# A change to a kernel

A Trainium2 kernel in raw Bass. Each change is traced through the code before it is run; then its result is given, and at the end why.

## The inputs

From the reference program:

~~~python
D_MODEL = 1024
BATCH = 1
SEQ = 256
DEPTH = 2
HEAD_DIM = 64
N_HEAD_SLOTS = D_MODEL // HEAD_DIM
MIX_WIDTH = N_HEAD_SLOTS * HEAD_DIM
HEADS_PER_MIXER = N_HEAD_SLOTS // 2
KV_HEADS = 2
GROUP = HEADS_PER_MIXER // KV_HEADS
HQ = HEADS_PER_MIXER * HEAD_DIM
KVW = KV_HEADS * HEAD_DIM
Q_BLOCK = 128
NSA_CMP_LEN = 32
NSA_CMP_STRIDE = 16
NSA_SEL_LEN = 64
NSA_SEL_TOP = 8
NSA_WINDOW = 512
NSA_FORCE = 1e4
SWA_WINDOW = 128
MOBA_BLOCK = 256
MOBA_TOP = 3
MOBA_Q_CHUNK = 32
REL_BUCKETS = 32
REL_MAX_DIST = 128
D_FF = ((8 * D_MODEL // 3 + 255) // 256) * 256
RMS_EPS = 1e-6
NEG = -1e30
AB_WIDTH = HQ + 6 * KVW + 3 * HEADS_PER_MIXER + HQ + 2 * KVW
CD_WIDTH = HQ + 2 * KVW + 3 * HQ
N_EVEN = (DEPTH + 1) // 2
N_ODD = DEPTH // 2
DEPTH_2 = 1
MIX_WIDTH_2 = D_MODEL
D_CONV = MIX_WIDTH_2 // 2
D_SSM = MIX_WIDTH_2 - D_CONV
CONV_HEAD_DIM = 64
CONV_HEADS = D_CONV // CONV_HEAD_DIM
CONV_WIDTH = 3
SSM_GROUP_CH = 16
SSM_GROUPS = D_SSM // SSM_GROUP_CH
SSM_STATE = 64
N_MOD = 9
def setup_inputs(seed=0):
    out = dict(first_inputs(seed))
    for name, value in second_inputs(seed + 1).items():
        if name != "x":
            out[name + "_2"] = value
    return out
def setup_inputs(seed=0):
    import zlib
    import numpy as np
    out = dict(_drawn_inputs(seed))
    spreads = {}
    factors = {'swa_sinks': 8.0,
     'b_mod_2': 3.171,
     'ffn1_norm_2': 8.0,
     'mix_norm_2': 3.829,
     'lambda_re_2': 64.0,
     'lambda_im_2': 29.6,
     'log_dt_2': 40.12,
     'ssm_b_re_2': 42.832,
     'ssm_b_im_2': 39.384,
     'ssm_c_re_2': 44.232,
     'ssm_c_im_2': 34.904,
     'glu_b_2': 56.613,
     'out_norm_conv_2': 35.513,
     'out_norm_ssm_2': 32.341,
     'ffn2_norm_2': 8.0}
    for name, (base, spread) in spreads.items():
        noise = np.random.default_rng([zlib.crc32(name.encode()), seed]).standard_normal(out[name].shape)
        drawn = base * np.exp(spread * noise) if base else spread * noise
        out[name] = __import__('jax').numpy.asarray(drawn.astype(out[name].dtype))
    for name, factor in factors.items():
        out[name] = (out[name] * factor).astype(out[name].dtype)
    return out
~~~

## The kernel

This version passes the check below. Parts that the changes do not touch are left out, as marked.

~~~python
import math
from contextlib import ExitStack
import numpy as np
import concourse.bass as bass
from concourse import mybir
NEG = -1e30
RAW, HL, AHEAD = 5, 6, 4
COLS, HALF = 2048, 1024
WORK0, NWORK = 4, 4
LNEXP = "natural_log_exp_and_others"
def small_items():
    return [("mb", 168), ("nw", 64), ("f1n", 8), ("mxn", 8), ("f2n", 8), ("fin", 8),
# ... lines 13 to 29 left out
    def ffn(tag):
        out = []
        for j in range(22):
            out.append(("w", (tag, "in", j)))
            if j >= 2 and j % 2 == 0:
                out.append(("w", (tag, "dn", (j - 2) // 2)))
        return out + [("w", (tag, "dn", 10))]
# ... lines 37 to 59 left out
    def up(self, *events, by=1):
        self.n += by
        for ev in events:
            self.value[ev] = self.n
        return self.sem, by
    def at(self, event):
        return self.sem, self.value.get(event, 1) if Tally.counting else self.value[event]
    def now(self):
        return self.sem, self.n
# ... lines 69 to 74 left out
    def wait_ge(self, sem, v):
        if v > self.met.get(id(sem), 0):
            self.met[id(sem)] = v
            self.e.wait_ge(sem, v)
class Banks:
# ... lines 80 to 83 left out
        self.idle, self.bank, self.before, self.holder = list(range(self.n)), {}, {}, {}
    def take(self, key):
        i = self.idle.pop(0)
        self.bank[key], self.before[key], self.holder[i] = i, self.holder.get(i), key
        return i
    def give(self, key):
        self.idle.append(self.bank[key])
# ... lines 91 to 128 left out
        for _ in range(n):
# ... lines 130 to 135 left out
def build(nc, xT, small, vecs, ssm, consts, firsts, WS, scratch, out):
# ... lines 137 to 139 left out
    O = mybir.AluOpType
    F = mybir.ActivationFunctionType
# ... lines 142 to 150 left out
    with ctx:
        def sb(name, shape, dt=fp32):
            return ctx.enter_context(nc.sbuf_tensor(name, shape, dt))
        def tally(name):
            return Tally(nc, ctx, name)
        PS = ctx.enter_context(nc.psum_tensor("PS", [128, 8, 512], fp32))
# ... lines 157 to 162 left out
        TMP = sb("TMP", [128, 8, 256])
        SQ = sb("SQ", [128, 8, 256])
        HH = sb("HH", [128, 8, 256], f32r)
        HLo = sb("HLo", [128, 8, 256], f32r)
# ... lines 167 to 170 left out
        means2 = sb("means2", [128, 128])
        MV = sb("MV", [128, 168])
        AV = sb("AV", [128, 8])
        GV = sb("GV", [128, 8])
# ... lines 175 to 184 stand in the diff
        P, A, D, G = tally("pe_done"), tally("act_done"), tally("dve_done"), tally("pool_done")
        IN = [tally(f"chunk{i}") for i in range(RAW)]
        SMALL, XIN, FIRST, CONST = tally("small_in"), tally("x_in"), tally("first_in"), tally("const_in")
        CIN, C2IN = tally("c_in"), tally("cond_in")
# ... lines 189 to 194 stand in the diff
        def C(n):
            o, w = co[n]
            return CN[:, o:o + w]
        def FI(n):
            return SC[:, 10752 + fo[n][0]:10752 + fo[n][0] + fo[n][1]]
        def bank(key):
            return PS[:, WORK0 + banks.bank[key], :]
        def acc_tile(n):
            return PS[:, n // 2, (n % 2) * 256:(n % 2) * 256 + 256]
# ... lines 204 to 209 left out
        def flat(a):
            return a.rearrange("p a b -> p (a b)")
# ... lines 212 to 218 left out
        FMT = SC[:, 0:3328].rearrange("p (t n) -> p t n", t=13)
# ... lines 220 to 222 left out
        DUP = SC[:, 11904:12928].rearrange("p (s g n) -> p s g n", s=2, g=2)
        sqf = flat(SQ[:, :, :])
# ... lines 225 to 230 left out
        ge = sqf[0:24, 1400:1656]
# ... lines 232 to 235 left out
        H2 = [(HH[:, k, :], HLo[:, k, :]) for k in range(8)]
# ... lines 237 to 250 left out
        stick_flat = [(SC[:, 11904:12672], SC[:, 6656:7424], SC[:, 7424:8192]),
                      (sqf[:, 0:768], sqf[:, 768:1536], flat(TMP[:, 0:3, :]))]
        stick_cube = [[x.rearrange("p (h n) -> p h n", h=2) for x in f] for f in stick_flat]
        Wv = [WVT[:, i, :] for i in range(22)]
        rr = Wv[20]
# ... lines 256 to 280 stand in the diff
            idle = [0]
            opened = set()
            def mm(o, l, r, start, stop):
                return e.matmul(o, l, r, start=start, stop=stop, skip_group_check=True)
            def freed(key):
                return D.at(("free", key)) if ("free", key) in D.value else A.at(("free", key))
            def take(key):
                i = banks.take(key)
                last = banks.before[key]
                if last is not None and last[0] != "idle":
                    w.wait_ge(*freed(last))
                return PS[:, WORK0 + i, :]
# ... lines 293 to 299 left out
            def busy(n):
                idle[0] += 1
                key = ("idle", idle[0])
                ps = take(key)
                w.wait_ge(*G.at("zeros"))
                for i in range(2 * n):
                    mm(ps[:, 0:256], zb[:, 0:128], zb, True, True)
                banks.give(key)
# ... lines 308 to 316 left out
            def mm3(o, wt, src, k, start, stop, tag):
                w.wait_ge(*A.at(("hh", tag, k)))
                mm(o, wt[0], src[0], start, False)
# ... lines 320 to 327 stand in the diff
                        wt = [x.rearrange("p (t k n) -> p t k n", t=nt // 2, k=kt) for x in weight(key, half)]
                        for k in range(kt):
                            i = mm3(ps[:, h * 256:(h + 1) * 256], [x[:, t, k, :] for x in wt], src[k], k,
                                    h == 0 and k == 0, k == kt - 1, tag)
                        evs = [used(key, half)] if nt == 2 or h == 1 else []
                        i.then_inc(*P.up(("lin", key, pr), *evs))
                    banks.give((key, pr))
            def linear_tm(o, key, half, ks, wt, start, stop):
# ... lines 336 to 342 left out
                i.then_inc(*P.up(("lin", key, half), used(key, half)))
# ... lines 344 to 367 left out
            def total(ps, k, n, tag, first, last):
                w.wait_ge(*(G if ("total", tag, k) in G.value else D).at(("total", tag, k)))
                x = mm(ps[:, 0:256], means[:, :] if n == 1024 else means2[:, :], SQ[:, k, :], first, last)
                if last:
                    x.then_inc(*P.up(("sum", tag)))
# ... lines 373 to 395 left out
            def ffn(tag, slow):
# ... lines 397 to 409 left out
                for j in range(22):
# ... lines 411 to 413 left out
                    if j == 0:
                        wt.append([x.rearrange("p (k n) -> p k n", k=8) for x in weight(key, 1)])
                        turns = [(g, k) for k in range(8) for g in range(2)]
# ... lines 417 to 598 left out
            def stick_scores(g):
                for i in range(2):
                    hs = slice(i * 64, i * 64 + 64)
                    q, kk = FMT[hs, 4 + g, :], FMT[hs, 8 + g, :]
# ... lines 603 to 629 left out
            drain("cd", CD)
            linear_out("cdo")
# ... lines 632 to 692 stand in the diff
                for k in ks:
# ... lines 694 to 700 stand in the diff
            for k in (0, 2):
# ... lines 702 to 710 stand in the diff
            add_gated("end", 160)
            banks.give(("xs", "end"))
        def act(e):
            w = Waits(e)
            walk = Walk(plan, units, where, order)
            def fn(o, a, f, **k):
                return e.activation(o, a, f, **k)
            def high(us):
                for j, h in us:
                    if plan[j][0] == "w":
# ... lines 721 to 724 left out
                        fn(HI[:, s % HL, :], raw_half(j, h), F.Copy).then_inc(*A.up(("hi", s)))
            def use(key, half):
                high(walk.weight(key, half))
                walk.done(key, half)
# ... lines 729 to 746 left out
            def evacuate(key, dst, ev):
                w.wait_ge(*P.at(("lin", key, 0)))
                fn(dst, bank((key, 0)), F.Copy).then_inc(*A.up(("free", (key, 0)), ev))
# ... lines 750 to 763 left out
            def squares(tag, src, ready, n=8, SQ=SQ):
                for k in range(n):
                    w.wait_ge(*ready(k))
                    fn(SQ[:, k, :], src(k), F.Square).then_inc(*A.up(("sq", tag, k)))
# ... lines 768 to 780 left out
            def ffn(tag, slow):
# ... lines 782 to 923 left out
            def stick_scores(g):
                zf, af, lf = stick_flat[g % 2]
# ... lines 926 to 931 left out
            def stick_sums(g):
                zf, af, lf = stick_flat[g % 2]
# ... lines 934 to 949 left out
            add_normed("f1", "cdo", 64)
            w.wait_ge(*C2IN.at("cond"))
            fn(CB[:, :], CB[:, :], F.Silu).then_inc(*A.up("cact"))
# ... lines 953 to 971 stand in the diff
                evacuate(("in2", n), flat(U[:, 2 * n:2 * n + 2, :]), "u" if n else "u0")
            for n in range(6):
# ... lines 974 to 993 stand in the diff
                for h in range(2):
                    j = 2 * pr + h
# ... lines 996 to 1002 stand in the diff
            for j in range(4):
                w.wait_ge(*D.at(("yn", j)))
# ... lines 1005 to 1011 stand in the diff
            modulate("f3", 144, 152)
            ffn("f3", lambda j: None)
            add_gated("end", 160)
            root("end", 0)
        def dve(e):
# ... lines 1017 to 1037 left out
            def use(key, half):
                low(walk.weight(key, half))
                walk.done(key, half)
# ... lines 1041 to 1045 left out
                e.scalar_tensor_tensor(q, ps[:, 0:256], 1e-6, r, O.add, O.mult).then_inc(*D.up(("free", ("xs", tag))))
# ... lines 1047 to 1074 left out
            def total(tag, k, SQ=SQ):
                w.wait_ge(*A.at(("sq", tag, k + 1)))
                e.tensor_tensor(SQ[:, k, :], SQ[:, k, :], SQ[:, k + 1, :], O.add).then_inc(*D.up(("total", tag, k)))
# ... lines 1078 to 1198 left out
            def cmp_windows(s):
                w.wait_ge(*DUPED.at("in"))
                for hp in range(2):
                    rows = slice(hp * 64, hp * 64 + 64)
                    src = DUP[rows, s, 0, :]
# ... lines 1204 to 1210 left out
                e.scalar_tensor_tensor(s3, bank(("cs", qt))[:, 0:8 * nk].rearrange("p (h k) -> p h k", h=8), 0.125,
                                       BI[:, 0:8, bo:bo + 16 * (nk - 1) + 1:16], O.mult, O.add) \
# ... lines 1213 to 1251 left out
            def ts(o, a, x, y, f, g=None, ev=()):
                w.wait_ge(*D.now())
                if g is None:
                    e.tensor_scalar(o, a, x, None, f).then_inc(*D.up(*ev))
                else:
                    e.tensor_scalar(o, a, x, y, f, g).then_inc(*D.up(*ev))
# ... lines 1258 to 1260 left out
            def tt(o, a, b, f, ev=()):
                w.wait_ge(*D.now())
                e.tensor_tensor(o, a, b, f).then_inc(*D.up(*ev))
            def exp_exact(o, x):
# ... lines 1265 to 1276 left out
                w.wait_ge(*D.now())
                yield e.tensor_scalar(kint[:, :], kint[:, :], 23, None, O.logical_shift_left).then_inc(*D.up())
                yield tt(o, x3, kint[:, :].bitcast(fp32), O.mult)
            def rates():
# ... lines 1281 to 1288 left out
                yield ts(r_, th, 3.1415925, -3.1415925, O.min, O.max, ev=["angle"])
                w.wait_ge(*A.at("abs"))
                yield ts(c1, c1, -0.5, math.pi / 2, O.mult, O.add, ev=["cosarg"])
                yield tt(cs, s1, s1, O.mult)
# ... lines 1293 to 1301 stand in the diff
                w.wait_ge(*D.now())
                yield e.reciprocal(d1, d1).then_inc(*D.up())
                yield tt(qr, nr, S("lre"), O.mult)
                yield tt(d2, ni, S("lim"), O.mult)
# ... lines 1306 to 1325 left out
            def stick_sums(g):
                (zf, af, lf), zm = stick_flat[g % 2], stick_cube[g % 2][0]
                w.wait_ge(*A.at(("sl", g)))
                e.scalar_tensor_tensor(lf, zf, 0.0, af, O.max, O.add).then_inc(*D.up(("sf", g)))
                for i in range(2):
                    w.wait_ge(*P.at(("sc", g, i)))
                    e.tensor_tensor(zm[:, i, :], zm[:, i, :], bank(("sc", g, i))[:, 0:384], O.add) \
                        .then_inc(*D.up(("free", ("sc", g, i)), ("sz", g, i)))
# ... lines 1334 to 1342 left out
            for i in range(4):
                out_parts("cdo", i)
# ... lines 1345 to 1457 stand in the diff
            r = root("ssmy", 1)
            for j in range(4):
                e.scalar_tensor_tensor(Y[:, j, :], Y[:, j, :], S("ons")[:, j:j + 1], r, O.mult, O.mult) \
# ... lines 1461 to 1467 stand in the diff
            modulate("f3", 144, 152, S("f2n"))
            ffn("f3", iter(()))
# ... lines 1470 to 1474 left out
        def pool(e):
            w = Waits(e)
            def totals(tag):
                for k in (0, 2):
                    w.wait_ge(*A.at(("sq", tag, k + 1)))
                    e.tensor_tensor(SQ[:, k, :], SQ[:, k, :], SQ[:, k + 1, :], O.add) \
                        .then_inc(*G.up(("total", tag, k)))
# ... lines 1482 to 1488 left out
            def skewed(hh):
                skh = bass.AP(scratch.tensor, hh * 8 * 384, [[1, 128], [384, 8], [1, 256]])
                e.dma_start(BR.rearrange("p (h n) -> p h n", h=8), skh).then_inc(*SKEW.up(hh, by=16))
            e.memset(zeros[:, :], 0.0).then_inc(*G.up("zeros"))
            e.memset(means[:, :], 1.0 / 1024).then_inc(*G.up())
            e.memset(means2[:, :], 1.0 / 512).then_inc(*G.up())
            e.memset(eps[:, 0:1], 1e-6).then_inc(*G.up())
            e.memset(nones[:, :], -1.0).then_inc(*G.up("consts"))
            for q in range(2):
                w.wait_ge(*A.at(("free", ("tab", q))))
                e.dma_start(scratch[8 * q:8 * q + 8, :], vbs[q]).then_inc(*TABOUT.up(q, by=16))
# ... lines 1500 to 1504 left out
            add_normed("cd")
            w.wait_ge(*D.at(("col", 95)))
# ... lines 1507 to 1518 stand in the diff
                return e.tensor_tensor(o, a, b, f).then_inc(*G.up(*ev))
            def double(n):
                g3 = G0[:, 0:16 * n].rearrange("p (i t) -> p i t", i=16)
                prb, pib = [q.unsqueeze(2).to_broadcast([128, 16, n]) for q in (pr, pi)]
# ... lines 1523 to 1528 left out
            def square(x, y, o, p):
                tt(a1, x, x, O.mult)
                tt(a2, y, y, O.mult)
                tt(p, x, y, O.mult)
# ... lines 1533 to 1579 stand in the diff
            w = Waits(e)
            e.dma_start(CB[:, :], vecs[0:1, :].to_broadcast([128, 1024])).then_inc(*CIN.up("c", by=16))
            e.dma_start(SM[:, :], small).then_inc(*SMALL.up("in", by=16))
            for j, p in enumerate(plan):
                if j >= RAW:
                    kind, key = plan[j - RAW]
                    if kind == "mod":
                        w.wait_ge(*D.at(("col", 2 * key + 1)))
# ... lines 1588 to 1591 left out
                e.dma_start(rawt[:, j % RAW, :], WS[j]).then_inc(*IN[j % RAW].up(j, by=16))
            w.wait_ge(*D.at("result"))
            e.dma_start(out, TMP[:, :, :]).then_inc(*OUT.up("all", by=16))
# ... lines 1595 to 1606 left out
        def _(e):
            pe(e)
        @block.scalar
        def _(e):
            act(e)
        @block.vector
        def _(e):
            dve(e)
        @block.gpsimd
        def _(e):
            pool(e)
        @block.sync
        def _(e):
# ... lines 1620 to 1648 left out
def kernel(**inputs):
# ... lines 1650 to 1653 left out
    def col(v):
# ... lines 1655 to 1680 left out
    for j, (kind, key) in enumerate(plan):
# ... lines 1682 to 1685 left out
        elif key[0] in ("ab", "cd", "in2"):
# ... lines 1687 to 1689 left out
        elif key[0] in ("abo", "cdo", "o2"):
# ... lines 1691 to 1747 left out
~~~

## The check

Each version is built for the chip and then run in the instruction-level simulator with its race detector on. The run must end, and the outputs must be finite and agree with the reference within bounds. A version can fail by a data race, a semaphore race, a deadlock, NaN or inf, wrong values, a read of memory that it has not written, or a refusal by the build. The simulator fills memory that was never written with NaN and refuses most reads of bytes that still belong to an earlier tile.

## Change 1, to the kernel above

~~~diff
--- before.py
+++ after.py
@@ -175,10 +175,9 @@
         CB = sb("CB", [128, 1024])
         WVT = sb("WVT", [128, 22, 16])
         RS = sb("RS", [128, 4, 256])
-        HF = sb("HF", [128, 2, 256])
         HDH = sb("HDH", [128, 3, 256], f32r)
         HDL = sb("HDL", [128, 3, 256], f32r)
-        SIL = sb("SIL", [128, 2, 256])
+        FB = sb("FB", [128, 1024])
         SC = sb("SC", [128, 13312])
         eps = sb("eps", [128, 2])
         kint = sb("kint", [128, 16], i32)
@@ -189,6 +188,7 @@
         TABOUT, SKEW, DUPED, SSMIN, OUT = (tally("tab_out"), tally("skewed"), tally("doubled"), tally("ssm_in"),
                                            tally("out_done"))
         banks = Banks(NWORK)
+        HF, SIL = [FB[:, o:o + 512].rearrange("p (a n) -> p a n", a=2) for o in (0, 512)]
         def S(n):
             o, w = so[n]
             return SM[:, o:o + w]
@@ -256,25 +256,29 @@
         dt_, th, n_, r_, s1, c1, cs, sn = Wv[0:8]
         x1, x2, x3 = Wv[8:11]
         nr, ni, d1, d2, qr, qi = Wv[10:16]
-        turns = {32: Wv[0:2], 64: Wv[2:4], 128: Wv[4:6]}
-        TB = SC[:, 0:8192].rearrange("p (i c t) -> p i c t", i=16, c=2)
+        turn32, rho = Wv[0:2], Wv[2]
+        ar, ai = Wv[21], ni
+        tmpf = flat(TMP[:, :, :])
+        def states(x):
+            return x.rearrange("p (c i n) -> p c i n", c=2, i=16)
+        TB = SC[:, 0:2048].rearrange("p (i c t) -> p i c t", i=16, c=2)
         TR, TI = TB[:, :, 0, :], TB[:, :, 1, :]
-        BT = SC[:, 8192:9216].rearrange("p (c u s) -> p c u s", c=2, u=4)
-        CRE, CIM = SC[:, 9216:9728], SC[:, 9728:10240]
-        BB = SC[:, 10240:11264].rearrange("p (c n) -> p c n", c=2)
-        B2 = SC[:, 11264:11776]
-        BRI = SC[:, 11776:12800]
-        G0 = SC[:, 10240:12288]
-        U = SC[:, 10240:11264].rearrange("p (t n) -> p t n", t=4)
-        Z = SC[:, 11264:12288].rearrange("p (t n) -> p t n", t=4)
-        GE = SC[:, 12288:13312].rearrange("p (t n) -> p t n", t=4)
+        RA = SC[:, 2048:3072].rearrange("p (i t) -> p i t", i=16)
+        G0 = SC[:, 2048:2560]
+        CRAW = states(SC[:, 2048:3072])
+        BT = SC[:, 3072:7168].rearrange("p (c l u s) -> p c l u s", c=2, l=4, u=4)
+        CL = SC[:, 7168:11264].rearrange("p (c i l n) -> p c i l n", c=2, i=16, l=4)
+        KT = SC[:, 11264:13312].rearrange("p (u l n) -> p u l n", u=4, l=4)
+        BRAW = SC[:, 12288:13312]
+        BBF = [SC[:, 11264:12288], sqf[:, 0:1024], sqf[:, 1024:2048], sqf[:, 0:1024]]
+        BB = [states(x) for x in BBF]
+        U = FB.rearrange("p (t n) -> p t n", t=4)
+        Z = PS[:, 2:4, :].rearrange("p b (t n) -> p (b t) n", t=2)
+        GE = SQ[:, 4:8, :]
+        G2 = [(HDH[:, k, :], HDL[:, k, :]) for k in range(3)] + [H2[7]]
         CY, Y = TMP[:, 0:4, :], TMP[:, 4:8, :]
-        CNEG = flat(HF[:, :, :])
-        def v_slot(i):
-            return [sqf[:, (i % 2) * 1024 + q * 256:(i % 2) * 1024 + (q + 1) * 256] for q in range(4)]
-        def x_slot(i):
-            x = flat(Y) if i % 2 == 0 else flat(GE)
-            return [x[:, q * 256:(q + 1) * 256] for q in range(4)]
+        HS = [x.rearrange("p (c i t) -> p c i t", c=2, i=4)
+              for x in (tmpf[:, 1024:1536], tmpf[:, 1536:2048], sqf[:, 1536:2048], flat(RS[:, 0:2, :]))]
         def pe(e):
             w = Waits(e)
             walk = Walk(plan, units, where, order)
@@ -320,8 +324,8 @@
                 mm(o, wt[1], src[0], False, False)
                 w.wait_ge(*D.at(("hlo", tag, k)))
                 return mm(o, wt[0], src[1], False, stop)
-            def linear_fm(key, src, tag, kt, nt):
-                for pr in range(nt // 2):
+            def linear_fm(key, src, tag, kt, nt, prs=None):
+                for pr in prs or range(nt // 2):
                     ps = take((key, pr))
                     for h in range(2):
                         half, t = (2 * pr + h) * 2 // nt, (2 * pr + h) % (nt // 2)
@@ -632,61 +636,78 @@
             add_normed("f1", 64)
             modulate("f1", 80)
             def turn(j):
-                if j in (2, 3):
-                    ps = take(("turn", j - 2))
-                    w.wait_ge(*G.at("bb"))
+                if j in (5, 6, 9, 10, 13, 14, 17, 18):
+                    n, c = (j - 5) // 4, (j - 5) % 4
+                    ps = take(("turn", n, c))
+                    w.wait_ge(*D.at(("bb", n)))
                     for u in range(4):
-                        x = e.transpose(ps[:, u * 128:(u + 1) * 128], BB[:, j - 2, u * 128:(u + 1) * 128], C("ident"))
-                    x.then_inc(*P.up(("turn", j - 2)))
-                    banks.give(("turn", j - 2))
+                        x = e.transpose(ps[:, u * 128:(u + 1) * 128],
+                                        BBF[n][:, c * 512 + u * 128:c * 512 + (u + 1) * 128], C("ident"))
+                    x.then_inc(*P.up(("turn", n, c)))
+                    banks.give(("turn", n, c))
+            def lags(j):
+                if j == 11:
+                    ps = take("kk")
+                    w.wait_ge(*D.at(("cl", 2)))
+                    for i in range(16):
+                        o = ps[32 * (i % 4):32 * (i % 4) + 32, i // 4 * 96:i // 4 * 96 + 96]
+                        for c in range(2):
+                            x = mm(o, BB[0][:, c, i, :], CL[:, c, i, 0:3, :], i < 4 and c == 0, c == 1)
+                    x.then_inc(*P.up("kk"))
+                    banks.give("kk")
             ffn("f1", turn)
             add_normed("f2", 88)
             modulate("f2", 104)
-            ffn("f2", lambda j: None)
+            ffn("f2", lags)
             add_gated("in2", 112)
             modulate("in2", 128)
-            def drive(i):
-                ut, rows = i // 4, slice(32 * (i % 4), 32 * (i % 4) + 32)
-                ps = take(("drive", i))
+            def drive(b):
+                ps = take(("drive", b)).rearrange("p (u c t) -> p u c t", u=4, c=2)
+                rows = slice(32 * b, 32 * b + 32)
                 w.wait_ge(*A.at("u"))
-                mm(ps[:, 0:256], BT[rows, 0, ut, :], U[rows, ut, :], True, True)
-                mm(ps[:, 256:512], BT[rows, 1, ut, :], U[rows, ut, :], False, True).then_inc(*P.up(("drive", i)))
-                banks.give(("drive", i))
-            def emit(i):
-                ut, rows, col = i // 4, slice(32 * (i % 4), 32 * (i % 4) + 32), slice(i * 32, i * 32 + 32)
-                oo = PS[rows, ut // 2, (ut % 2) * 256:(ut % 2) * 256 + 256]
-                xs = x_slot(i)
-                w.wait_ge(*G.at(("xp", i)))
-                w.wait_ge(*D.at(("xd", i)))
-                w.wait_ge(*SSMIN.at("c"))
-                mm(oo, CRE[:, col], xs[0], ut % 2 == 0, False)
-                mm(oo, CRE[:, col], xs[1], False, False)
-                mm(oo, CNEG[:, col], xs[3], False, False)
-                mm(oo, CIM[:, col], xs[2], False, True).then_inc(*P.up(("emit", i)))
-            def wave(n):
-                for i in (2 * n - 4, 2 * n - 3):
-                    if 0 <= i < 16:
-                        emit(i)
-                for i in (2 * n, 2 * n + 1):
-                    if i < 16:
-                        drive(i)
-            for n in range(2):
+                for u in range(4):
+                    for c in range(2):
+                        for n in range(4):
+                            t = U[rows, u, 4 - n:253 - n:4] if n else U[rows, u, 0:256:4]
+                            x = mm(ps[:, u, c, min(n, 1):64], BT[rows, c, n, u, :], t, u == 0 and c == 0 and n == 0, n == 3)
+                x.then_inc(*P.up(("drive", b)))
+                banks.give(("drive", b))
+            def near(u):
+                o4, u4 = [x.rearrange("p (m j) -> p m j", j=4) for x in (acc_tile(u), U[:, u, :])]
+                w.wait_ge(*D.at("kt"))
+                w.wait_ge(*A.at("u" if u > 1 else "u0"))
+                mm(o4[:, :, 1:4], KT[:, u, 0, :], u4[:, :, 1:4], u % 2 == 0, False)
+                mm(o4[:, :, 0:1], KT[:, u, 3, :], u4[:, :, 0:1], False, False)
+                mm(o4[:, :, 2:4], KT[:, u, 1, :], u4[:, :, 1:3], False, False)
+                mm(o4[:, :, 3:4], KT[:, u, 2, :], u4[:, :, 1:2], False, False)
+            def emit(b):
+                w.wait_ge(*D.at(("h", b)))
+                for u in range(4):
+                    for n in range(4):
+                        for c in range(2):
+                            k = u % 2 * 256 + n
+                            x = mm(PS[32 * b:32 * b + 32, u // 2, k:k + 253:4], CL[:, c, 4 * u + b, n, :],
+                                   HS[b][:, c, u, :], False, c == 1)
+                x.then_inc(*P.up(("emit", b)))
+            for n in range(8):
                 linear_fm(("in2", n), H2, "in2", 8, 2)
-            wave(0)
-            for n in range(6):
-                linear_fm(("in2", 2 + n), H2, "in2", 8, 2)
-                wave(n + 1)
+                if n in (1, 2):
+                    near(2 * n - 2)
+                    near(2 * n - 1)
+                    drive(2 * n - 2)
+                    drive(2 * n - 1)
+                if n in (4, 5):
+                    emit(n - 4)
+                if n in (5, 6):
+                    emit(n - 3)
+            linear_fm(("glu", 0), G2, "glu", 4, 4, [0])
             ps = take(("xs", "conv"))
-            wave(7)
             for k in (0, 2):
                 w.wait_ge(*D.at(("total", "conv", k)))
-                x = mm(ps[:, 0:256], means2[:, :], Z[:, k, :], k == 0, k == 2)
+                x = mm(ps[:, 0:256], means2[:, :], SQ[:, k, :], k == 0, k == 2)
             x.then_inc(*P.up(("sum", "conv")))
             banks.give(("xs", "conv"))
-            wave(8)
-            wave(9)
-            busy(12)
-            linear_fm(("glu", 0), H2[4:8], "glu", 4, 4)
+            linear_fm(("glu", 0), G2, "glu", 4, 4, [1])
             def out2(n, ks):
                 key = ("o2", n // 2)
                 wt = [x.rearrange("p (k n) -> p k n", k=8) for x in split(key, n % 2)]
@@ -694,7 +715,7 @@
                     i = mm3(acc_tile(n), [x[:, k, :] for x in wt], H2[k], k, n % 2 == 0 and k == 0, k == 7, "o2")
                 if ks[-1] == 7:
                     i.then_inc(*P.up(("acc", "o2", n), used(key, n % 2)))
-            for n in range(4):
+            for n in range(6):
                 weight(("o2", n // 2), n % 2)
                 out2(n, range(4))
             ps = take(("xs", "ssmy"))
@@ -702,9 +723,9 @@
                 total(ps, k, 512, "ssmy", k == 0, k == 2)
             banks.give(("xs", "ssmy"))
             for n in range(8):
-                if n > 3:
+                if n > 5:
                     weight(("o2", n // 2), n % 2)
-                out2(n, range(4, 8) if n < 4 else range(8))
+                out2(n, range(4, 8) if n < 6 else range(8))
             add_gated("f3", 136)
             modulate("f3", 152)
             ffn("f3", lambda j: None)
@@ -953,19 +974,29 @@
             e.preload_act_table_set(LNEXP)
             modulate("f1", 72, 80)
             def turn(j):
-                if j in (2, 3):
-                    w.wait_ge(*P.at(("turn", j - 2)))
-                    fn(BT[:, j - 2].rearrange("p u s -> p (u s)"), bank(("turn", j - 2)), F.Copy) \
-                        .then_inc(*A.up(("free", ("turn", j - 2))))
+                if j in (5, 6, 9, 10, 13, 14, 17, 18):
+                    n, c = (j - 5) // 4, (j - 5) % 4
+                    w.wait_ge(*P.at(("turn", n, c)))
+                    fn(BT[:, c, n].rearrange("p u s -> p (u s)"), bank(("turn", n, c)), F.Copy) \
+                        .then_inc(*A.up(("free", ("turn", n, c)), "bt"))
+            def lags(j):
+                if j == 0:
+                    w.wait_ge(*SSMIN.at("c"))
+                    fn(CL[:, 0, :, 0, :], CRAW[:, 0], F.Copy).then_inc(*A.up())
+                    fn(CL[:, 1, :, 0, :], CRAW[:, 1], F.Copy, scale=-1.0).then_inc(*A.up("c0"))
+                if j == 12:
+                    w.wait_ge(*P.at("kk"))
+                    w.wait_ge(*G.at("kt0"))
+                    for b in range(4):
+                        rows = slice(32 * b, 32 * b + 32)
+                        fn(KT[rows, :, 0:3, rows], bank("kk")[rows, 0:384].rearrange("p (u l n) -> p u l n", u=4, l=3),
+                           F.Copy).then_inc(*A.up(("free", "kk"), "kk"))
             ffn("f1", turn)
             add_normed("f2", "f1", 88)
             modulate("f2", 96, 104)
-            ffn("f2", lambda j: None)
+            ffn("f2", lags)
             add_gated("in2", 112)
             modulate("in2", 120, 128)
-            w.wait_ge(*SSMIN.at("c"))
-            fn(CNEG, CIM, F.Copy, scale=-1.0).then_inc(*A.up("cneg"))
-            w.wait_ge(*D.at("tables"))
             for n in range(2):
                 use(("in2", n), 0)
                 use(("in2", n), 1)
@@ -974,20 +1005,23 @@
                 use(("in2", 2 + n), 0)
                 use(("in2", 2 + n), 1)
                 if n < 2:
-                    evacuate(("in2", 2 + n), flat(Z[:, 2 * n:2 * n + 2, :]), ("c", n))
-            squares("conv", lambda j: CY[:, j, :], lambda j: D.at("conv"), n=4, SQ=Z)
+                    evacuate(("in2", 2 + n), flat(CY[:, 2 * n:2 * n + 2, :]), ("c", n))
+            e.preload_act_table_set("gelu_apprx_tanh_and_others")
+            w.wait_ge(*P.at(("emit", 3)))
+            for j in range(4):
+                fn(GE[:, j, :], acc_tile(j), F.Gelu_apprx_tanh).then_inc(*A.up(("ge", j)))
+            for j in range(4):
+                w.wait_ge(*A.at(("ge", j)))
+                if j == 3:
+                    w.wait_ge(*P.at(("lin", ("in2", 7), 0)))
+                fn(G2[j][0], GE[:, j, :], F.Copy).then_inc(*A.up(("hh", "glu", j)))
+            e.preload_act_table_set(LNEXP)
+            squares("conv", lambda j: CY[:, j, :], lambda j: D.at("conv"), n=4)
             root("conv", 0)
+            e.preload_act_table_set("sigmoid_and_others")
             for j in (0, 2):
                 w.wait_ge(*D.at(("cy", j + 1)))
                 parts("o2", j, CY[:, j:j + 2, :])
-            e.preload_act_table_set("gelu_apprx_tanh_and_others")
-            for j in range(4):
-                w.wait_ge(*D.at(("y", j)))
-                fn(GE[:, j, :], Y[:, j, :], F.Gelu_apprx_tanh).then_inc(*A.up(("ge", j)))
-            for j in range(4):
-                w.wait_ge(*A.at(("ge", j)))
-                fn(HH[:, 4 + j, :], GE[:, j, :], F.Copy).then_inc(*A.up(("hh", "glu", j)))
-            e.preload_act_table_set("sigmoid_and_others")
             for pr in range(2):
                 use(("glu", 0), pr)
                 w.wait_ge(*P.at(("lin", ("glu", 0), pr)))
@@ -996,7 +1030,7 @@
                     fn(Y[:, j, :], bank((("glu", 0), pr))[:, h * 256:(h + 1) * 256], F.Sigmoid,
                        bias=S("glub")[:, j:j + 1]).then_inc(*A.up(("sig", j), ("free", (("glu", 0), pr))))
             e.preload_act_table_set(LNEXP)
-            for n in range(4):
+            for n in range(6):
                 high(walk.weight(("o2", n // 2), n % 2))
             squares("ssmy", lambda j: Y[:, j, :], lambda j: D.at(("gl", j)), n=4)
             root("ssmy", 1)
@@ -1005,7 +1039,7 @@
                 w.wait_ge(*P.at(("lin", ("glu", 0), 1)))
                 parts("o2", 4 + j, Y[:, j:j + 1, :], n=1)
             for n in range(8):
-                if n > 3:
+                if n > 5:
                     high(walk.weight(("o2", n // 2), n % 2))
                 walk.done(("o2", n // 2), n % 2)
             add_gated("f3", 136)
@@ -1293,9 +1327,11 @@
                 yield ts(cs, cs, -2.0, 1.0, O.mult, O.add)
                 w.wait_ge(*A.at("cos"))
                 yield stt(sn, s1, 2.0, c1, O.mult, O.mult)
-                yield tt(nr, rr, cs, O.mult)
-                yield ts(nr, nr, 1.0, None, O.subtract)
+                yield tt(ar, rr, cs, O.mult)
+                yield ts(nr, ar, 1.0, None, O.subtract)
                 yield tt(ni, rr, sn, O.mult)
+                yield tt(rho, rr, rr, O.mult)
+                yield tt(rho, rho, rho, O.mult, ev=["rho"])
                 yield tt(d1, S("lre"), S("lre"), O.mult)
                 yield tt(d2, S("lim"), S("lim"), O.mult)
                 yield tt(d1, d1, d2, O.add)
@@ -1345,113 +1381,124 @@
             linear_out("cdo")
             add_normed("f1", 64, S("nw")[:, 40:48])
             modulate("f1", 72, 80, S("nw")[:, 48:56])
-            def powers():
-                for _ in range(20):
-                    yield
+            def times(o, x, qr, qi, turn, ev):
+                t1, t2 = [states(tmpf[:, o:o + 1024]) for o in (0, 1024)]
+                qrb, qib = [q.unsqueeze(1).unsqueeze(3).to_broadcast([128, 2, 16, 32]) for q in (qr, qi)]
+                yield tt(t1, x, qrb, O.mult)
+                yield tt(t2, x, qib, O.mult)
+                yield tt(o[:, 0], t1[:, 0], t2[:, 1], O.subtract if turn > 0 else O.add)
+                yield tt(o[:, 1], t1[:, 1], t2[:, 0], O.add if turn > 0 else O.subtract, ev=ev)
+            def inputs():
+                w.wait_ge(*SSMIN.at("b"))
+                yield from times(BB[0], states(BRAW), qr, qi, 1, [("bb", 0)])
+                for n in (1, 2, 3):
+                    if n == 3:
+                        w.wait_ge(*P.at(("turn", 1, 1)))
+                    yield from times(BB[n], BB[n - 1], ar, ai, 1, [("bb", n)])
                 w.wait_ge(*G.at(("powers", 32)))
                 w.wait_ge(*G.at("turns"))
-                for n in (32, 64, 128):
-                    m = min(16, 1024 // n)
-                    for i in range(0, 16, m):
-                        g3 = G0[:, 0:m * n].rearrange("p (i t) -> p i t", i=m)
-                        prb, pib = [q[:, i:i + m].unsqueeze(2).to_broadcast([128, m, n]) for q in turns[n]]
-                        tr, ti = TR[:, i:i + m, :], TI[:, i:i + m, :]
-                        yield tt(tr[:, :, n:2 * n], tr[:, :, 0:n], prb, O.mult)
-                        yield tt(g3, ti[:, :, 0:n], pib, O.mult)
-                        yield tt(tr[:, :, n:2 * n], tr[:, :, n:2 * n], g3, O.subtract)
-                        yield tt(ti[:, :, n:2 * n], ti[:, :, 0:n], prb, O.mult)
-                        yield tt(g3, tr[:, :, 0:n], pib, O.mult)
-                        yield tt(ti[:, :, n:2 * n], ti[:, :, n:2 * n], g3, O.add, ev=["tables"])
-            ffn("f1", powers(), 2)
+                g3 = G0.rearrange("p (i t) -> p i t", i=16)
+                prb, pib = [q.unsqueeze(2).to_broadcast([128, 16, 32]) for q in turn32]
+                yield tt(TR[:, :, 32:64], TR[:, :, 0:32], prb, O.mult)
+                yield tt(g3, TI[:, :, 0:32], pib, O.mult)
+                yield tt(TR[:, :, 32:64], TR[:, :, 32:64], g3, O.subtract)
+                yield tt(TI[:, :, 32:64], TI[:, :, 0:32], prb, O.mult)
+                yield tt(g3, TR[:, :, 0:32], pib, O.mult)
+                yield tt(TI[:, :, 32:64], TI[:, :, 32:64], g3, O.add, ev=["tables"])
+            def outputs():
+                yield
+                w.wait_ge(*A.at("c0"))
+                for n in (1, 2, 3):
+                    yield from times(CL[:, :, :, n, :], CL[:, :, :, n - 1, :], ar, ai, -1, [("cl", n)])
+                yield
+                yield
+                w.wait_ge(*A.at("kk"))
+                for u in range(4):
+                    yield e.tensor_scalar(KT[:, u, 3, :], C("ident"), S("ssmd")[:, u:u + 1], None, O.mult) \
+                        .then_inc(*D.up())
+                yield tt(KT[:, :, 0, :], KT[:, :, 0, :], KT[:, :, 3, :], O.add, ev=["kt"])
+            ffn("f1", inputs(), 1)
             add_normed("f2", 88, S("nw")[:, 56:64])
             modulate("f2", 96, 104, S("f1n"))
-            ffn("f2", iter(()))
+            ffn("f2", outputs(), 1)
             add_gated("in2", "f2", 112, 0.5)
             modulate("in2", 120, 128, S("mxn"))
             cv = S("conv").rearrange("p (k t) -> p k t", k=3)
-            def drive(i):
-                ps, m = bank(("drive", i)), v_slot(i)
-                both = sqf[:, (i % 2) * 1024:(i % 2) * 1024 + 512]
-                w.wait_ge(*P.at(("drive", i)))
-                w.wait_ge(*D.at("tables"))
-                if i > 1:
-                    w.wait_ge(*G.at(("xp", i - 2)))
-                    w.wait_ge(*D.at(("xd", i - 2)))
-                e.tensor_tensor(both, ps, TB[:, i].rearrange("p c t -> p (c t)"), O.mult).then_inc(*D.up())
-                e.tensor_tensor(m[2], ps[:, 256:512], TR[:, i, :], O.mult).then_inc(*D.up())
-                e.tensor_tensor(m[3], ps[:, 0:256], TI[:, i, :], O.mult) \
-                    .then_inc(*D.up(("v", i), ("free", ("drive", i))))
-            def scan(i):
-                m, xs = v_slot(i), x_slot(i)
-                ra = rr[:, i:i + 1].to_broadcast([128, 256])
-                w.wait_ge(*G.at(("v", i)))
-                e.tensor_tensor_scan(m[1], ra, m[0], 0.0, O.mult, O.add).then_inc(*D.up())
-                e.tensor_tensor_scan(m[3], ra, m[2], 0.0, O.mult, O.add).then_inc(*D.up(("scan", i)))
-                w.wait_ge(*D.now())
-                if i > 1:
-                    w.wait_ge(*P.at(("emit", i - 2)))
-                e.tensor_tensor(xs[0], TR[:, i, :], m[1], O.mult).then_inc(*D.up())
-                e.tensor_tensor(xs[3], TI[:, i, :], m[1], O.mult).then_inc(*D.up(("xd", i)))
-            def wave(n):
-                for i in (2 * n - 2, 2 * n - 1):
-                    if 0 <= i < 16:
-                        scan(i)
-                for i in (2 * n, 2 * n + 1):
-                    if i < 16:
-                        drive(i)
-            for n in range(2):
+            def scan(b4):
+                ps, t = bank(("drive", b4)).rearrange("p (i c t) -> p i c t", i=4, c=2), TB[:, b4:16:4]
+                af, bf, vf = sqf[:, 0:512], sqf[:, 512:1024], sqf[:, 1024:1536]
+                a, b = [x.rearrange("p (i c t) -> p i c t", i=4, c=2) for x in (af, bf)]
+                g, v = [x.rearrange("p (c i t) -> p c i t", c=2, i=4) for x in (af, vf)]
+                ra = RA[:, 4 * b4:4 * b4 + 4, :].rearrange("p i t -> p (i t)")
+                h = HS[b4]
+                w.wait_ge(*P.at(("drive", b4)))
+                w.wait_ge(*D.now())
+                e.tensor_tensor(a, ps, t, O.mult).then_inc(*D.up())
+                e.tensor_tensor(b[:, :, 0, :], ps[:, :, 0, :], t[:, :, 1, :], O.mult).then_inc(*D.up())
+                e.tensor_tensor(b[:, :, 1, :], ps[:, :, 1, :], t[:, :, 0, :], O.mult) \
+                    .then_inc(*D.up(("free", ("drive", b4))))
+                w.wait_ge(*D.now())
+                e.tensor_tensor(v[:, 0], a[:, :, 0, :], a[:, :, 1, :], O.add).then_inc(*D.up())
+                e.tensor_tensor(v[:, 1], b[:, :, 0, :], b[:, :, 1, :], O.subtract).then_inc(*D.up())
+                w.wait_ge(*D.now())
+                w.wait_ge(*G.at("ra"))
+                for c in range(2):
+                    e.tensor_tensor_scan(af[:, c * 256:c * 256 + 256], ra, vf[:, c * 256:c * 256 + 256], 0.0,
+                                         O.mult, O.add).then_inc(*D.up())
+                w.wait_ge(*D.now())
+                for c in range(2):
+                    e.tensor_tensor(b[:, :, c, :], t[:, :, c, :], g[:, c], O.mult).then_inc(*D.up())
+                    e.tensor_tensor(v[:, c], t[:, :, 1 - c, :], g[:, c], O.mult).then_inc(*D.up())
+                w.wait_ge(*D.now())
+                e.tensor_tensor(h[:, 0], b[:, :, 0, :], b[:, :, 1, :], O.add).then_inc(*D.up())
+                e.tensor_tensor(h[:, 1], v[:, 0], v[:, 1], O.subtract).then_inc(*D.up(("h", b4)))
+            def conv(c, key):
+                z, x = [flat(y[:, 2 * c:2 * c + 2, :]) for y in (Z, CY)]
+                w.wait_ge(*P.at(("lin", key, 0)))
+                w.wait_ge(*A.at(("c", c)))
+                e.tensor_tensor(z, x, bank((key, 0)), O.mult).then_inc(*D.up(("free", (key, 0))))
+                w.wait_ge(*D.now())
+                for j in (2 * c, 2 * c + 1):
+                    e.tensor_scalar(CY[:, j, :], Z[:, j, :], cv[:, 2, j:j + 1], None, O.mult).then_inc(*D.up())
+                    w.wait_ge(*D.now())
+                    e.scalar_tensor_tensor(CY[:, j, 1:256], Z[:, j, 0:255], cv[:, 1, j:j + 1], CY[:, j, 1:256],
+                                           O.mult, O.add).then_inc(*D.up())
+                    w.wait_ge(*D.now())
+                    e.scalar_tensor_tensor(CY[:, j, 2:256], Z[:, j, 0:254], cv[:, 0, j:j + 1], CY[:, j, 2:256],
+                                           O.mult, O.add).then_inc(*D.up())
+            def gated(c, key):
+                y = flat(CY[:, 2 * c:2 * c + 2, :])
+                w.wait_ge(*P.at(("lin", key, 0)))
+                w.wait_ge(*D.now())
+                e.tensor_tensor(y, y, bank((key, 0)), O.mult).then_inc(*D.up("conv", ("free", (key, 0))))
+            for n in range(8):
                 use(("in2", n), 0)
                 use(("in2", n), 1)
-            wave(0)
-            for n in range(6):
-                key = ("in2", 2 + n)
-                use(key, 0)
-                use(key, 1)
-                c = n % 2
-                if n in (2, 3):
-                    z = flat(Z[:, 2 * c:2 * c + 2, :])
-                    w.wait_ge(*P.at(("lin", key, 0)))
-                    w.wait_ge(*A.at(("c", c)))
-                    e.tensor_tensor(z, z, bank((key, 0)), O.mult).then_inc(*D.up(("free", (key, 0))))
-                    w.wait_ge(*D.now())
-                    for j in (2 * c, 2 * c + 1):
-                        e.tensor_scalar(CY[:, j, :], Z[:, j, :], cv[:, 2, j:j + 1], None, O.mult).then_inc(*D.up())
-                        w.wait_ge(*D.now())
-                        e.scalar_tensor_tensor(CY[:, j, 1:256], Z[:, j, 0:255], cv[:, 1, j:j + 1], CY[:, j, 1:256],
-                                               O.mult, O.add).then_inc(*D.up())
-                        w.wait_ge(*D.now())
-                        e.scalar_tensor_tensor(CY[:, j, 2:256], Z[:, j, 0:254], cv[:, 0, j:j + 1], CY[:, j, 2:256],
-                                               O.mult, O.add).then_inc(*D.up())
+                if 0 < n < 5:
+                    scan(n - 1)
                 if n in (4, 5):
-                    y = flat(CY[:, 2 * c:2 * c + 2, :])
-                    w.wait_ge(*P.at(("lin", key, 0)))
-                    w.wait_ge(*D.now())
-                    e.tensor_tensor(y, y, bank((key, 0)), O.mult).then_inc(*D.up("conv", ("free", (key, 0))))
-                wave(n + 1)
-            wave(7)
-            total("conv", 0, Z)
-            total("conv", 2, Z)
+                    conv(n - 4, ("in2", n))
+                if n == 6:
+                    gated(0, ("in2", 6))
+            for j in range(4):
+                w.wait_ge(*A.at(("hh", "glu", j)))
+                e.tensor_tensor(G2[j][1], GE[:, j, :], G2[j][0].bitcast(fp32), O.subtract) \
+                    .then_inc(*D.up(("hlo", "glu", j)))
+            gated(1, ("in2", 7))
+            total("conv", 0)
+            total("conv", 2)
             r = root("conv", 0)
-            wave(8)
             for j in range(4):
                 e.scalar_tensor_tensor(CY[:, j, :], CY[:, j, :], S("onc")[:, j:j + 1], r, O.mult, O.mult) \
                     .then_inc(*D.up(("cy", j)))
                 if j % 2:
                     parts("o2", j - 1, CY[:, j - 1:j + 1, :])
-            for j in range(4):
-                w.wait_ge(*P.at(("emit", 15)))
-                e.scalar_tensor_tensor(Y[:, j, :], U[:, j, :], S("ssmd")[:, j:j + 1], acc_tile(j), O.mult, O.add) \
-                    .then_inc(*D.up(("y", j)))
-            for j in range(4):
-                w.wait_ge(*A.at(("hh", "glu", j)))
-                e.tensor_tensor(HLo[:, 4 + j, :], GE[:, j, :], HH[:, 4 + j, :].bitcast(fp32), O.subtract) \
-                    .then_inc(*D.up(("hlo", "glu", j)))
             for pr in range(2):
                 use(("glu", 0), pr)
                 for j in (2 * pr, 2 * pr + 1):
                     w.wait_ge(*A.at(("sig", j)))
                     e.tensor_tensor(Y[:, j, :], Y[:, j, :], GE[:, j, :], O.mult).then_inc(*D.up(("gl", j)))
-            for n in range(4):
+            for n in range(6):
                 low(walk.weight(("o2", n // 2), n % 2))
             for k in (0, 2):
                 total("ssmy", k)
@@ -1461,7 +1508,7 @@
                     .then_inc(*D.up(("yn", j)))
                 parts("o2", 4 + j, Y[:, j:j + 1, :], n=1)
             for n in range(8):
-                if n > 3:
+                if n > 5:
                     low(walk.weight(("o2", n // 2), n % 2))
                 walk.done(("o2", n // 2), n % 2)
             add_gated("f3", "o2", 136, 1.0)
@@ -1507,12 +1554,7 @@
             e.dma_start(CB[:, :], vecs[1:2, :].to_broadcast([128, 1024])).then_inc(*C2IN.up("cond", by=16))
             add_normed("f1")
             w.wait_ge(*D.at(("x", "f1", 7)))
-            e.dma_start(SC[:, 9216:10240], ssm[:, 1024:2048]).then_inc(*SSMIN.up("c", by=16))
-            e.dma_start(BRI, ssm[:, 0:1024]).then_inc(*SSMIN.up("b", by=16))
-            br, bi = [BRI[:, c * 512:c * 512 + 512].rearrange("p (i n) -> p i n", i=16) for c in range(2)]
-            bb = [BB[:, c, :].rearrange("p (i n) -> p i n", i=16) for c in range(2)]
-            b2 = B2.rearrange("p (i n) -> p i n", i=16)
-            qrb, qib = [q.unsqueeze(2).to_broadcast([128, 16, 32]) for q in (qr, qi)]
+            e.dma_start(BRAW, ssm[:, 0:1024]).then_inc(*SSMIN.up("b", by=16))
             pr, pi, a1, a2 = Wv[16:20]
             def tt(o, a, b, f, ev=()):
                 w.wait_ge(*G.now())
@@ -1533,47 +1575,29 @@
                 w.wait_ge(*G.now())
                 e.tensor_scalar(p, p, 2.0, None, O.mult).then_inc(*G.up())
                 tt(o, a1, a2, O.subtract, ev=["turns"])
-            w.wait_ge(*SSMIN.at("b"))
             w.wait_ge(*D.at("rates"))
-            tt(bb[0], br, qrb, O.mult)
-            tt(b2, bi, qib, O.mult)
-            tt(BB[:, 0, :], BB[:, 0, :], B2, O.subtract)
-            tt(bb[1], bi, qrb, O.mult)
-            tt(b2, br, qib, O.mult)
-            tt(BB[:, 1, :], BB[:, 1, :], B2, O.add, ev=["bb"])
+            w.wait_ge(*D.at(("hlo", "f1", 7)))
             e.memset(TR[:, :, 0:1], 1.0).then_inc(*G.up())
             e.memset(TI[:, :, 0:1], 0.0).then_inc(*G.up())
             e.tensor_copy(pr, cs).then_inc(*G.up())
             e.tensor_copy(pi, sn).then_inc(*G.up())
-            w.wait_ge(*P.at(("turn", 1)))
+            square(pr, pi, pr, pi)
+            square(pr, pi, pr, pi)
             for n in (1, 2, 4, 8, 16):
                 double(n)
-                square(pr, pi, *(turns[32] if n == 16 else (pr, pi)))
-            square(*turns[32], *turns[64])
-            square(*turns[64], *turns[128])
+                square(pr, pi, *(turn32 if n == 16 else (pr, pi)))
+            w.wait_ge(*D.at("tables"))
+            e.dma_start(SC[:, 2048:3072], ssm[:, 1024:2048]).then_inc(*SSMIN.up("c", by=16))
             add_normed("f2")
+            w.wait_ge(*A.at("c0"))
+            w.wait_ge(*D.at("rho"))
+            for b in range(4):
+                e.tensor_copy(RA[:, 4 * b:4 * b + 4, :], rho[:, b:16:4].unsqueeze(2).to_broadcast([128, 4, 64]))                     .then_inc(*G.up())
+            w.wait_ge(*G.now())
+            e.memset(RA[:, :, 0:1], 0.0).then_inc(*G.up("ra"))
+            w.wait_ge(*P.at("kk"))
+            e.memset(KT, 0.0).then_inc(*G.up("kt0"))
             add_gated("in2")
-            def drive(i):
-                m = v_slot(i)
-                w.wait_ge(*D.at(("v", i)))
-                e.tensor_tensor(m[0], m[0], m[1], O.add).then_inc(*G.up())
-                e.tensor_tensor(m[2], m[3], m[2], O.subtract).then_inc(*G.up(("v", i)))
-            def scan(i):
-                m, xs = v_slot(i), x_slot(i)
-                w.wait_ge(*D.at(("scan", i)))
-                if i > 1:
-                    w.wait_ge(*P.at(("emit", i - 2)))
-                e.tensor_tensor(xs[1], TI[:, i, :], m[3], O.mult).then_inc(*G.up())
-                e.tensor_tensor(xs[2], TR[:, i, :], m[3], O.mult).then_inc(*G.up(("xp", i)))
-            def wave(n):
-                for i in (2 * n - 2, 2 * n - 1):
-                    if 0 <= i < 16:
-                        scan(i)
-                for i in (2 * n, 2 * n + 1):
-                    if i < 16:
-                        drive(i)
-            for n in range(9):
-                wave(n)
             add_gated("f3")
             add_gated("end")
         def sp(e):
~~~

### Trace

1. Hunks in order.
   - `HF`/`SIL` become views of `FB` (1024 floats, same bytes).
   - The `SC` map is redrawn: `TB` 0:2048, `RA`/`G0`/`CRAW` from 2048, `BT` 3072:7168, `CL` 7168:11264, `KT` 11264:13312 over `BB[0]` and `BRAW`. `Z` moves to PSUM banks 2-3, `GE` to `SQ[:, 4:8]`, and `HS` to pieces of `TMP`, `SQ` and `RS`.
   - `linear_fm` gains `prs`.
   - PE: eight transposes, `lags`, and new `drive`, `near`, `emit`; six early `o2` halves.
   - ACT: `bt`, `c0` and `kk` copies; Gelu reads `acc_tile` directly.
   - DVE: `rho`, `times`, `inputs`, `outputs`, and four scans of 2x256.

2. Do the algebra and shapes hold? `BB[n]` is B·a^n. `drive` with n=0 reads `0:256:4`, 64 columns. For n=3 it reads `1:250:4`, 63 columns, into `1:64`. State m is thus the state at time 4m. `emit` at offset n applies `CL[n]` = C·a^n. CL holds (Cr, -Ci), and `turn=-1` gives x0·ar + x1·ai and x1·ar - x0·ai, the correct product. `near` adds lag 0 for j=1..3, lag 1 for j=2,3 and lag 2 for j=3. The j=0 column gets only D (`KT[3]`), because the state already contains u[4m]. Nothing is counted twice.

3. Scan signs: v0 = dr·cos + di·sin and v1 = dr·sin - di·cos, which is minus the imaginary part. Then h0 = cos·g0 + sin·g1 and h1 = sin·g0 - cos·g1, the right rotation back. `square` runs twice before doubling, so the table step is 4 angles; `rho` is rr^4. `RA[:, :, 0:1]` = 0 restarts each 64-long segment, and `rho[:, b:16:4]` matches `TB[:, b4:16:4]`.

4. PSUM written-bits. `drive` has start only at u=c=n=0. The Trainium skill's PSUM page says that clears the whole bank over the written quadrants, and later non-start writes overwrite where the bit is clear. For n=0 each (u,c) strip is overwritten, then 1:64 accumulates. In `kk`, i=0..3 with c=0 start four different quadrants, and i=4..15 use new columns. In `near`, u=0 and u=2 start banks 0 and 1, while tile 1 finds clear bits. `emit` has no start and adds to columns that `near` filled. All consistent.

5. `SC` reuse. Could the DMA into 2048:3072 hit `G0`? It waits `D.at("tables")`, which is after DVE's last `G0` use, and DVE had waited `turns` from pool. `RA` is written after `A.at("c0")`, the last read of `CRAW`. `KT` is cleared after `P.at("kk")`, and PE's transposes of `BB[0]` precede that. DVE's reads of `BRAW` and `BB[0]` precede `tables`, which pool had waited. ACT fills the blocks after `kt0`; DVE writes `KT[3]` after `A.at("kk")`; PE waits `kt`.

6. Temporaries. `BBF[3]` reuses `BBF[1]`: `w.wait_ge(*P.at(("turn", 1, 1)))` covers both turns of `BB[1]`, and `times` into `BB[2]` is earlier on DVE with `D.now()` waits. `times` uses all of `TMP` during both FFNs. The FFN bodies are left out; the visible modulate results live in `HH`/`HLo`.

7. Generator lengths. The old one gave 20+24 = 44 yields at 2 per j over 22 j. The new `inputs` gives 16+6 = 22 at rate 1, an exact fit. `outputs` gives 1+12+2+4+1 = 20. `bb0` arrives at j=3 before the turn at 5, and `bb3` at j=15 before 17. `cl2` at j=8 precedes `lags` at 11, and DVE's `kk` wait falls at j=15 after ACT's j=12. No circle there. `rates` gains two yields; its driver is left out.

8. Work banks from in2 0, labelled b0..b3: in2_0 b0, in2_1 b1, drive0 b2, drive1 b3, in2_2 b0, drive2 b1, drive3 b2 (waits scan0), in2_3 b3 (scan1), in2_4 b0, in2_5 b1 (scan2), in2_6 b2 (scan3), in2_7 b3 (ACT's evacuation), glu0 b0 (conv0), conv sum b1 (conv1), glu1 b2 (gated0). DVE does scan3 and conv0 at n=4, conv1 at 5 and gated0 at 6. Each wait points backwards.

9. Could glu 0 wait on ACT for ever? ACT's `root("conv", 0)` needs the conv sum, which PE issues after glu 0, while ACT's `use(("glu", 0), 0)` comes later still. Glu 0's weights must therefore be split ahead, by the end of `use(("in2", 7), 1)`. With `AHEAD` = 4, the two following units are glu 0 and 1. `Walk` is left out, so this is the barest spot. Six early `o2` halves fill exactly `HL` = 6 slots, the last needing glu 1's slot, which is free by then. Half 6 needs half 0's second pass, which PE issues before it.

10. State slots. `HS[2]` is `sqf[1536:2048]`, under `GE`; ACT writes GE after `P.at(("emit", 3))`, and matmuls complete in order. `HS[3]` is `RS[:, 0:2]`, rewritten by root conv after the same wait. `HS[0]` and `HS[1]` lie under `Y`, written after glu's matmuls. `CY` uses `TMP[0:4]`, disjoint from them. Conv squares take `SQ[0:4]` after `D.at("conv")`, past the scans.

11. Same-engine order: `scan` begins with `D.now()`, which covers the previous scan's reads of `af` and `bf`. Each stage of it is preceded by another wait, and `conv` waits between its dependent steps. No stale read was found.

12. `G2[3]` is `H2[7]`: ACT waits `P.at(("lin", ("in2", 7), 0))` at j=3, and DVE waits that hh event. `drive` reads `BT` with only `A.at("u")`, which is a later count on the same tally as `bt`. `near(0)` and `near(1)` wait `u0`, and tiles 2 and 3 wait `u`.

13. PSUM `Z`: DVE products take one PSUM input each and write fp32. PE touches banks 0-1 and the work banks meanwhile. `out2(4)` writes bank 2 only after hh of o2, hence after conv. ACT's Gelu on banks 0-1 follows emit 3, and the next PE write there follows glu. No bank collision. The three-free-dimension operands of `times` fit three 3-D patterns. `SSMIN` b and c are now separated by `tables`.

14. Weighing: no fault follows from the printed lines. The riskiest new access is GE over `HS[2]`, closed by `P.at(("emit", 3))`. What remains is the unseen weight look-ahead and the driver of `rates`. The forecast is a pass.

Verdict before the run: it passes the check (chance of passing: 77 in 100).

### Result

The version passed the check. It also gave the right result on a Trainium2 chip.

## Why change 1 passed

A near version failed with a data race:

~~~text
RaceCondition: Single-core race (core 0)
WRITE(HH) without proper synchronization with prior op READ(HH) which is PE instruction #7362, but this WRITE is only synchronized with PE instructions through #7348.
Prior Instruction I-7889 :  PE Matmult out=[dt.float32@PS_set+2560:[[4096, 128], [1, 256]]] in=[dt.float32r@HH_set+1024:[[2048, 128], [1, 256]], dt.float32r@LO_set+4608:[[6144, 128], [1, 128]]] start_tensor_calc=False stop_tensor_calc=False tile_size=(128, 128) tile_position=(0, 0) 
[cut]
~~~

From that version to this one:

~~~diff
--- before.py
+++ after.py
@@ -276,4 +276,5 @@
         Z = PS[:, 2:4, :].rearrange("p b (t n) -> p (b t) n", t=2)
         GE = SQ[:, 4:8, :]
+        G2 = [(HDH[:, k, :], HDL[:, k, :]) for k in range(3)] + [H2[7]]
         CY, Y = TMP[:, 0:4, :], TMP[:, 4:8, :]
         HS = [x.rearrange("p (c i t) -> p c i t", c=2, i=4)
@@ -700,5 +701,5 @@
                 if n in (5, 6):
                     emit(n - 3)
-            linear_fm(("glu", 0), H2[4:8], "glu", 4, 4, [0])
+            linear_fm(("glu", 0), G2, "glu", 4, 4, [0])
             ps = take(("xs", "conv"))
             for k in (0, 2):
@@ -707,5 +708,5 @@
             x.then_inc(*P.up(("sum", "conv")))
             banks.give(("xs", "conv"))
-            linear_fm(("glu", 0), H2[4:8], "glu", 4, 4, [1])
+            linear_fm(("glu", 0), G2, "glu", 4, 4, [1])
             def out2(n, ks):
                 key = ("o2", n // 2)
@@ -1012,5 +1013,7 @@
             for j in range(4):
                 w.wait_ge(*A.at(("ge", j)))
-                fn(HH[:, 4 + j, :], GE[:, j, :], F.Copy).then_inc(*A.up(("hh", "glu", j)))
+                if j == 3:
+                    w.wait_ge(*P.at(("lin", ("in2", 7), 0)))
+                fn(G2[j][0], GE[:, j, :], F.Copy).then_inc(*A.up(("hh", "glu", j)))
             e.preload_act_table_set(LNEXP)
             squares("conv", lambda j: CY[:, j, :], lambda j: D.at("conv"), n=4)
@@ -1480,5 +1483,5 @@
             for j in range(4):
                 w.wait_ge(*A.at(("hh", "glu", j)))
-                e.tensor_tensor(HLo[:, 4 + j, :], GE[:, j, :], HH[:, 4 + j, :].bitcast(fp32), O.subtract) \
+                e.tensor_tensor(G2[j][1], GE[:, j, :], G2[j][0].bitcast(fp32), O.subtract) \
                     .then_inc(*D.up(("hlo", "glu", j)))
             gated(1, ("in2", 7))
~~~

`emit(3)` is issued right after projection ("in2", 6), so `w.wait_ge(*P.at(("emit", 3)))` lets ACT proceed while ("in2", 7) may still be reading every `H2` slot. In the near version ACT then wrote `HH[:, 4 + j, :]`.

The message fits: the read at `HH_set+1024` is `HH[:, 4, :]`, since 4 x 256 = 1024, with a `LO` weight. PE was ordered only through #7348. `mm3` issues three matmuls per k, so the second one at k = 4, the `wt[1]` one, is the 14th of ("in2", 7). 7348 + 14 = 7362 if #7348 is the last matmul of `emit(3)`. The pair is therefore likely that matmul and ACT's j = 0 copy.

This version places `G2[0]` to `G2[2]` in `HDH`/`HDL`, which ("in2", 7) does not read. Only `G2[3]` is `H2[7]`, and before j = 3 ACT runs `w.wait_ge(*P.at(("lin", ("in2", 7), 0)))`. That increment sits on the projection's last matmul, and matmuls complete in order (skill page). DVE's write of `G2[3][1]` follows through `A.at(("hh", "glu", j))`. The deciding rule comes from the message: a write needs a wait that covers the earlier read on the other engine.

The trace in hindsight. The forecast was right. Step 12 holds the deciding line, the j = 3 wait on ("in2", 7). It never asks why slots 0 to 2 moved to `HDH`/`HDL` or what read those before, and step 14 ranks `GE` over `HS[2]` as riskier.
Step 1 is false in "eight transposes": `turn` runs at eight j values with four `e.transpose` each, 32 in all. Its "Pool: 64-step powers" is also wrong: Pool's `double(n)` for n up to 16 fills 32 table columns, and DVE's `inputs` computes columns 32:64.
Steps 6, 7 and 9 leaned on left-out lines: the FFN bodies, the driver of `rates` and `Walk`. Step 9's "must therefore be split ahead" is inferred. Step 10's root write is unseen too. The pass settles these doubts for this version in the simulator; the chip run separately gave the right result.

To carry over. When a consumer is moved ahead of a later matmul group, list the operands that group still reads, and check that each early write goes to other bytes or waits for that group's own last matmul.
